# Second feed-forward product: operand ring slots laid out so that one instruction splits left and right together, with the low parts shared by GpSimd and VectorE on alternate steps

A Trainium2 kernel in raw Bass, reviewed for correctness before it was run.

## The reference

~~~python
import jax, jax.numpy as jnp
from jax import lax
import numpy as np
D_MODEL = 1024
BATCH = 1
SEQ = 1024
DEPTH = 1
CHUNK = 64
PLE_DIM = 256
EPS = 1e-6
LRU_WIDTH = D_MODEL // 2
LRU_BLOCKS = 8
LRU_BLOCK = LRU_WIDTH // LRU_BLOCKS
CONV_WIDTH = 4
LRU_C = 8.0
N_Q_HEADS = 8
N_KV_HEADS = 2
HEAD_DIM = 64
Q_GROUP = N_Q_HEADS // N_KV_HEADS
WINDOW = 128
WINDOW_CHUNKS = WINDOW // CHUNK
ATTN_WIDTH = N_Q_HEADS * HEAD_DIM
KV_WIDTH = N_KV_HEADS * HEAD_DIM
MIX_WIDTH = LRU_WIDTH + ATTN_WIDTH
IN_WIDTH = 2 * LRU_WIDTH + ATTN_WIDTH + 2 * KV_WIDTH
D_FF = 4 * D_MODEL
NEG_INF = -1e30
kernel_name = "hymba_rglru_swa_sink_alibi_block"
def rmsnorm(x, g):
    xf = x.astype(jnp.float32)
    y = xf * lax.rsqrt(jnp.mean(xf * xf, axis=-1, keepdims=True) + EPS)
    return (y * g.astype(jnp.float32)).astype(x.dtype)
def causal_depthwise_conv(x, w, b):
    s = x.shape[1]
    xp = jnp.pad(x, ((0, 0), (CONV_WIDTH - 1, 0), (0, 0)))
    out = b
    for k in range(CONV_WIDTH):
        out = out + xp[:, k:k + s] * w[k]
    return out
def _lin_rec_combine(e1, e2):
    a1, b1 = e1
    a2, b2 = e2
    return a1 * a2, a2 * b1 + b2
def rg_lru(x, w_a, b_a, w_i, b_i, lam):
    bsz, s, _ = x.shape
    xb = x.reshape(bsz, s, LRU_BLOCKS, LRU_BLOCK)
    r = jax.nn.sigmoid((jnp.einsum('bsnc,ncd->bsnd', xb, w_a).reshape(bsz, s, LRU_WIDTH) + b_a).astype(jnp.float32))
    ig = jax.nn.sigmoid((jnp.einsum('bsnc,ncd->bsnd', xb, w_i).reshape(bsz, s, LRU_WIDTH) + b_i).astype(jnp.float32))
    log_a = LRU_C * r * jax.nn.log_sigmoid(lam.astype(jnp.float32))
    a = jnp.exp(log_a)
    mult = jnp.sqrt(-jnp.expm1(2.0 * log_a))
    bterm = mult * (ig * x.astype(jnp.float32))
    _, h = lax.associative_scan(_lin_rec_combine, (a, bterm), axis=1)
    return h.astype(x.dtype)
def alibi_slopes(n_heads):
    return jnp.power(2.0, -8.0 * jnp.arange(1, n_heads + 1, dtype=jnp.float32) / n_heads)
def chunk_window_attention(q, k, v, sinks):
    bsz, s = q.shape[:2]
    nc = s // CHUNK
    pad = (WINDOW_CHUNKS - 1) * CHUNK
    kw = WINDOW_CHUNKS * CHUNK
    qc = q.reshape(bsz, nc, CHUNK, N_KV_HEADS, Q_GROUP, HEAD_DIM)
    kp = jnp.pad(k, ((0, 0), (pad, 0), (0, 0), (0, 0))).reshape(bsz, nc + WINDOW_CHUNKS - 1, CHUNK, N_KV_HEADS, HEAD_DIM)
    vp = jnp.pad(v, ((0, 0), (pad, 0), (0, 0), (0, 0))).reshape(bsz, nc + WINDOW_CHUNKS - 1, CHUNK, N_KV_HEADS, HEAD_DIM)
    kb = jnp.concatenate([kp[:, w:w + nc] for w in range(WINDOW_CHUNKS)], axis=2)
    vb = jnp.concatenate([vp[:, w:w + nc] for w in range(WINDOW_CHUNKS)], axis=2)
    scores = jnp.einsum('bcqhgd,bckhd->bhgcqk', qc, kb,
                        preferred_element_type=jnp.float32) * (HEAD_DIM ** -0.5)
    qi = jnp.arange(CHUNK)
    kj = jnp.arange(kw)
    dist = jnp.abs(pad + qi[:, None] - kj[None, :]).astype(jnp.float32)
    slopes = alibi_slopes(N_Q_HEADS).reshape(N_KV_HEADS, Q_GROUP)
    bias = -slopes[:, :, None, None, None] * dist[None, None, None]
    key_pos = jnp.arange(nc)[:, None] * CHUNK - pad + kj[None, :]
    valid = (key_pos >= 0)[None, None, None, :, None, :]
    scores = jnp.where(valid, scores + bias[None], NEG_INF)
    sink = jnp.broadcast_to(sinks.astype(jnp.float32).reshape(1, N_KV_HEADS, Q_GROUP, 1, 1, 1),
                            scores.shape[:-1] + (1,))
    probs = jax.nn.softmax(jnp.concatenate([scores, sink], axis=-1), axis=-1)[..., :kw]
    out = jnp.einsum('bhgcqk,bckhd->bcqhgd', probs.astype(v.dtype), vb)
    return out.reshape(bsz, s, ATTN_WIDTH)
def setup_inputs(seed: int = 0) -> dict:
    key = jax.random.key(seed)
    ks = jax.random.split(key, 24)
    f32 = jnp.float32
    def nrm(k, shape, scale):
        return jax.random.normal(k, shape, f32) * scale
    def gain(k, shape):
        return 1.0 + 0.05 * jax.random.normal(k, shape, f32)
    a0 = jax.random.uniform(ks[10], (DEPTH, LRU_WIDTH), f32, 0.9, 0.999)
    base = a0 ** (1.0 / LRU_C)
    lam = jnp.log(base) - jnp.log1p(-base)
    return {
        "x": nrm(ks[0], (BATCH, SEQ, D_MODEL), 1.0),
        "p": nrm(ks[1], (DEPTH, BATCH, SEQ, PLE_DIM), 1.0),
        "g_mix": gain(ks[2], (DEPTH, D_MODEL)),
        "w_in": nrm(ks[3], (DEPTH, D_MODEL, IN_WIDTH), D_MODEL ** -0.5),
        "w_conv": nrm(ks[4], (DEPTH, CONV_WIDTH, LRU_WIDTH), CONV_WIDTH ** -0.5),
        "b_conv": nrm(ks[5], (DEPTH, LRU_WIDTH), 0.02),
        "w_lru_a": nrm(ks[6], (DEPTH, LRU_BLOCKS, LRU_BLOCK, LRU_BLOCK), LRU_BLOCK ** -0.5),
        "b_lru_a": nrm(ks[7], (DEPTH, LRU_WIDTH), 0.02),
        "w_lru_i": nrm(ks[8], (DEPTH, LRU_BLOCKS, LRU_BLOCK, LRU_BLOCK), LRU_BLOCK ** -0.5),
        "b_lru_i": nrm(ks[9], (DEPTH, LRU_WIDTH), 0.02),
        "lru_lambda": lam,
        "sinks": nrm(ks[11], (DEPTH, N_Q_HEADS), 0.5),
        "g_lru_out": gain(ks[12], (DEPTH, LRU_WIDTH)),
        "g_attn_out": gain(ks[13], (DEPTH, ATTN_WIDTH)),
        "w_out": nrm(ks[14], (DEPTH, MIX_WIDTH, D_MODEL), MIX_WIDTH ** -0.5),
        "g_ffn": gain(ks[15], (DEPTH, D_MODEL)),
        "w_ff1": nrm(ks[16], (DEPTH, D_MODEL, D_FF), D_MODEL ** -0.5),
        "w_ff2": nrm(ks[17], (DEPTH, D_FF, D_MODEL), D_FF ** -0.5),
        "g_ple": gain(ks[18], (DEPTH, D_MODEL)),
        "w_ple_gate": nrm(ks[19], (DEPTH, D_MODEL, D_MODEL), D_MODEL ** -0.5),
        "w_ple_proj": nrm(ks[20], (DEPTH, PLE_DIM, D_MODEL), PLE_DIM ** -0.5),
        "g_final": gain(ks[21], (D_MODEL,)),
    }
def reference(x, p, g_mix, w_in, w_conv, b_conv, w_lru_a, b_lru_a, w_lru_i, b_lru_i,
              lru_lambda, sinks, g_lru_out, g_attn_out, w_out, g_ffn, w_ff1, w_ff2,
              g_ple, w_ple_gate, w_ple_proj, g_final):
    bsz, s, _ = x.shape
    o1 = LRU_WIDTH
    o2 = 2 * LRU_WIDTH
    o3 = o2 + ATTN_WIDTH
    o4 = o3 + KV_WIDTH
    for i in range(DEPTH):
        h = rmsnorm(x, g_mix[i])
        z = h @ w_in[i]
        lx, lg = z[..., :o1], z[..., o1:o2]
        q = z[..., o2:o3].reshape(bsz, s, N_Q_HEADS, HEAD_DIM)
        k = z[..., o3:o4].reshape(bsz, s, N_KV_HEADS, HEAD_DIM)
        v = z[..., o4:].reshape(bsz, s, N_KV_HEADS, HEAD_DIM)
        lx = causal_depthwise_conv(lx, w_conv[i], b_conv[i])
        y_lru = rg_lru(lx, w_lru_a[i], b_lru_a[i], w_lru_i[i], b_lru_i[i], lru_lambda[i])
        y_lru = rmsnorm(y_lru * jax.nn.gelu(lg), g_lru_out[i])
        y_att = rmsnorm(chunk_window_attention(q, k, v, sinks[i]), g_attn_out[i])
        x = x + jnp.concatenate([y_lru, y_att], axis=-1) @ w_out[i]
        h = rmsnorm(x, g_ffn[i])
        x = x + jnp.square(jax.nn.relu(h @ w_ff1[i])) @ w_ff2[i]
        gate = jax.nn.sigmoid(rmsnorm(x, g_ple[i]) @ w_ple_gate[i])
        x = x + gate * (p[i] @ w_ple_proj[i])
    return rmsnorm(x, g_final)
_drawn_inputs = setup_inputs
def setup_inputs(seed=0):
    import zlib
    import numpy as np
    out = dict(_drawn_inputs(seed))
    spreads = {}
    factors = {'b_lru_a': 21.369, 'b_lru_i': 8.0, 'g_ple': 25.929}
    for name, (base, spread) in spreads.items():
        noise = np.random.default_rng([zlib.crc32(name.encode()), seed]).standard_normal(out[name].shape)
        drawn = base * np.exp(spread * noise) if base else spread * noise
        out[name] = __import__('jax').numpy.asarray(drawn.astype(out[name].dtype))
    for name, factor in factors.items():
        out[name] = (out[name] * factor).astype(out[name].dtype)
    return out
~~~

## The kernel before

This version passed the check below.

Parts that the change does not touch are left out, as marked.

~~~python
from contextlib import ExitStack
import numpy as np
import concourse.bass as bass
from concourse import mybir
F32 = mybir.dt.float32
F32R = mybir.dt.float32r
ALU = mybir.AluOpType
ACT = mybir.ActivationFunctionType
AX = mybir.AxisListType
P = 128
SEQ = 1024
D = 1024
KD = D // P
HALF = SEQ // 2
LRU = D // 2
LT = LRU // P
ATT = D // 2
HD = 64
NQ, NKV = 8, 2
CHUNK = 64
KVW = NKV * HD
IN_W = 2 * LRU + ATT + 2 * KVW
FF = 4 * D
PLE = 256
EPS = 1e-6
NEG_INF = -1e30
UNITS = SEQ // (2 * CHUNK)
PAD = CHUNK
PIECE = 2048
HP = PIECE // 2
QP = HP // 2
STAGES = 4
IN_PIECES = IN_W // 256
OUT_PIECES = 4
FF_BLOCK = 256
FF_BLOCKS = FF // FF_BLOCK
GATE_PIECES = D // 256
PARTS = ((0, HALF), (HALF, HALF // 2), (HALF + HALF // 2, HALF // 2))
LAST = len(PARTS) - 1
FF_FIRST = IN_PIECES + OUT_PIECES
GATE_FIRST = FF_FIRST + 2
IN_GROUPS = 4 * IN_PIECES
L_GROUPS = 16
A_GROUPS = 16
L0 = IN_GROUPS
A0 = L0 + L_GROUPS
MAIN_GROUPS = A0 + A_GROUPS
IN_BANKS = 4
OUT_BANKS = 3
A_BANKS = (1, 2, 0, 3)
FIRST_FF = ((1, 2, 0, 3), (4, 5, 1, 2))
GATE_AT = [7, 10, 13, 16]
H_MIX, H_LRU, H_ATT, H_PLE = 0, 16, 24, 32
SS_MIX, SS_LRU, SS_ATT, SS_FFN, SS_PLE, SS_FIN = 0, 2, 4, 6, 8, 10
SQ_TILES = [8, 8, 4, 4, 4, 4, 8, 8, 8, 8] + [12, 4, 4]
SQ_BY = [sum(SQ_TILES[:n + 1]) for n in range(len(SQ_TILES))]
RING = 2
GATE_TOKENS = (PARTS[0], (HALF, HALF), PARTS[1], PARTS[2])
CELLS = [(m, t) for t in (0, 1) for m in range(4)] + [(m, 0) for m in range(4, KD)] + [
    (m, t) for t in (2, 3) for m in range(4, KD)]
LATE_CELLS = [c for c in CELLS if c[1] > 0]
GATE_BANKS = (0, 1, 5, 6)
SP_STORES, ACT_STORES = (slice(0, 2), slice(4, 6)), (slice(2, 4), slice(6, 8))
POOL_OUT, DVE_OUT = (7,), range(7)
LAST_HALVES = PARTS[LAST][1] // P
FIN_BANKS = (4, 5)
RING_FREE = 2
SPLIT_SUMS = (SS_MIX, SS_MIX + 1, SS_ATT, SS_ATT + 1, SS_FFN, SS_PLE, SS_PLE + 1)
PRODUCTS = 7
PLAIN = 2
STEPS = PRODUCTS * FF_BLOCKS
NARROW = STEPS - FF_BLOCKS
SUM_BANKS = (0, 1, 3, 2)
QUADRANTS = (((LT, 0), (0, 0), (LT, 1), (0, 1)), ((LT, 0), (0, 0), (LT, 1)), ((LT, 0), (0, 0)), ((LT, 0), (LT, 1)),
             ((0, 0),), ((LT, 1),), ((0, 1),))
ADDS = [LT * len(q) for q in QUADRANTS]
ADDS_BY = [sum(ADDS[:i + 1]) for i in range(PRODUCTS)]
LATE_SETS = (13, 14, 15)
FF_ORDER = tuple(range(LT, KD)) + tuple(range(LT))
WARM, WARM_END = 9, 7
VEC = {}
# ... lines 82 to 85 left out
NVEC = sum(v.stop - v.start for v in VEC.values())
def build(nc, x, p, vectors, gates_w, w_in, w_out, w_ff1, w_ff2, w_ple_gate, w_ple_proj, alibi, out):
    ctx = ExitStack()
    with ctx:
        KB = 1024
# ... lines 91 to 93 left out
        def sem(name):
            return ctx.enter_context(nc.semaphore(name))
        XT, HH, HL, WH, WL, ST = 0, 32 * KB, 64 * KB, 96 * KB, 112 * KB, 128 * KB
        T, Y, G, Q = 144 * KB, 160 * KB, 176 * KB, 192 * KB
        KV = 208 * KB
# ... lines 99 to 117 left out
        v_second = at("v_second", Y + 12 * KB, [P, SEQ // CHUNK // 2, P])
        prob = at("prob", G, [P, 2, 1024])
        probT = at("probT", G + 8 * KB, [P, 1024])
        bias = at("bias", G + 12 * KB, [P, 512])
        r_ffn = at("r_ffn", ST + 3 * 4 * HP, [P, SEQ])
        raw = ((at("raw00", G, [P, LT, HALF]), at("raw01", T, [P, LT, HALF])),
               (at("raw10", T + 8 * KB, [P, LT, HALF]), at("raw11", Q, [P, LT, HALF])))
        usq = at("usq", KV + 4 * (PAD + SEQ), [P, 2, HALF])
        u22 = at("u22", Y + 12 * KB, [P, 2, HALF])
        w1_raw = (at("w1_raw0", WL + 8 * KB, [P, PIECE]), at("w1_raw1", WL, [P, PIECE]))
        slot_at = (WH + 8 * KB, WH + 12 * KB, ST, ST + 4 * KB, ST + 8 * KB, Y, Y + 4 * KB)
        slot_hi = [at(f"slot_hi{i}", o, [P, LT, P], F32R)[:, :, :] for i, o in enumerate(slot_at)]
        slot_lo = [at(f"slot_lo{i}", o + 2 * KB, [P, LT, P], F32R)[:, :, :] for i, o in enumerate(slot_at)]
        s2_raw = at("s2_raw", slot_at[1] + 2 * KB, [P, LT, P])[:, :, :]
        s4_raw = at("s4_raw", Y + 8 * KB, [P, LT, P])[:, :, :]
        s1_raw = at("s1_raw", Y + 10 * KB, [P, LT, P])[:, :, :]
        w2_set = at("w2_set", WH, [P, 2, D])
        late_set = (at("late_set0", T, [P, 2, D]), at("late_set1", T + 8 * KB, [P, 2, D]), at("late_set2", G, [P, 2, D]))
        ring_at = (WL + 8 * KB, WL, WH + 8 * KB, WH, Y, Y + 8 * KB, Q, Q + 8 * KB)
        left_hi = [at(f"left_hi{i}", o, [P, HALF], F32R) for i, o in enumerate(ring_at)]
        left_lo = [at(f"left_lo{i}", o + 2 * KB, [P, HALF], F32R) for i, o in enumerate(ring_at)]
        left_raw = [at(f"left_raw{i}", o + 2 * KB, [P, HALF]) for i, o in enumerate(ring_at)]
        right_hi = [at(f"right_hi{i}", o + 4 * KB, [P, HALF], F32R) for i, o in enumerate(ring_at)]
        right_lo = [at(f"right_lo{i}", o + 6 * KB, [P, HALF], F32R) for i, o in enumerate(ring_at)]
        right_raw = [at(f"right_raw{i}", o + 6 * KB, [P, HALF]) for i, o in enumerate(ring_at)]
        t_hi = {1: at("t1_hi", G + 8 * KB, [P, LT, HALF], F32R), 2: at("t2_hi", T, [P, LT, HALF], F32R),
                3: h_hi[:, 0:LT, 0:HALF], 4: at("t4_hi", Q + 8 * KB, [P, LT, HALF], F32R)}
        t_lo = {1: at("t1_lo", G, [P, LT, HALF], F32R), 2: at("t2_lo", T + 8 * KB, [P, LT, HALF], F32R),
                3: h_lo[:, 0:LT, 0:HALF], 4: at("t4_lo", Q, [P, LT, HALF], F32R)}
        t_raw = {1: raw[0][0], 2: raw[1][0], 3: at("t3_raw", Y, [P, LT, HALF]), 4: raw[1][1]}
        late = at("late", KV, [P, 2, HALF])
        sq3 = at("sq3", KV, [P, RING, HALF])
        pT = at("pT", T + 8 * KB, [P, 2, SEQ])
        pT_hi = at("pT_hi", T, [P, 2, SEQ], F32R)
        pT_lo = at("pT_lo", T + 8 * KB, [P, 2, SEQ], F32R)
        pw_hi = at("pw_hi", G + 8 * KB, [P, PIECE], F32R)
        pw_lo = at("pw_lo", G, [P, PIECE], F32R)
        pw_raw = at("pw_raw", G, [P, PIECE])
        kept = at("kept", Y, [P, KD, HALF])
        gt = at("gt", Q, [P, 2, HALF])
        r_fin = at("r_fin", KV, [P, SEQ])
        sq2 = at("sq2", Q + 4 * KB, [P, RING, HALF])
        acc2 = at("acc2", KV + 4 * (PAD + SEQ), [P, SEQ])
        total_lo = at("total_lo", T + 4 * KB, [P, SEQ], F32R)
        att_total_hi = at("att_total_hi", T + 12 * KB, [P, SEQ], F32R)
        ffn_total_hi = at("ffn_total_hi", KV, [P, SEQ], F32R)
# ... lines 164 to 182 left out
        bank = [ctx.enter_context(nc.psum_tensor(f"bank{i}", [P, HALF], F32)) for i in range(8)]
# ... lines 184 to 203 left out
            sem(n) for n in ("gelu_done", "vt_read", "exp_done", "pt0_read", "pp_high", "gate_sig", "x_scaled"))
        dve_chain, lam_abs, lam_ready, h_ready, main_free, conv_done, lru_m2, state_done = (
            sem(n) for n in ("dve_chain", "lam_abs", "lam_ready", "h_ready", "main_free", "conv_done", "lru_m2",
                             "state_done"))
        y_done, y_normed, s_read, max_done, den_done, pt1_read, o_read, pads_ready = (
            sem(n) for n in ("y_done", "y_normed", "s_read", "max_done", "den_done", "pt1_read", "o_read",
                             "pads_ready"))
        att_normed, ffn_scaled, ffn_high, ffn_ready = (
            sem(n) for n in ("att_normed", "ffn_scaled", "ffn_high", "ffn_ready"))
        w1_in = (sem("w1_in0"), sem("w1_in1"))
        w1_high, w1_split, s_made, prod_done = (sem(n) for n in ("w1_high", "w1_split", "s_made", "prod_done"))
        w2_in, w2_made, w2_spilled = (sem(n) for n in ("w2_in", "w2_made", "w2_spilled"))
        late_in, late_made = sem("late_in"), sem("late_made")
        p1_read, p5_read, u2_made, c22_made, c12_made, c21_made = (
            sem(n) for n in ("p1_read", "p5_read", "u2_made", "c22_made", "c12_made", "c21_made"))
        u_scaled, u_squared, u_summed = sem("u_scaled"), sem("u_squared"), sem("u_summed")
        spilled_b22, spilled_t12, spilled_b21, spilled_b11 = (
            sem(n) for n in ("spilled_b22", "spilled_t12", "spilled_b21", "spilled_b11"))
        r_banked, step_done = sem("r_banked"), sem("step_done")
        ring_in = [sem(f"ring_in{i}") for i in range(8)]
        left_high, left_ready, right_high, right_ready = (
            sem(n) for n in ("left_high", "left_ready", "right_high", "right_ready"))
        t_made, t_high, t_ready = ({i: sem(f"{n}{i}") for i in (1, 2, 3, 4)} for n in ("t_made", "t_high", "t_ready"))
        fin_diagonal, fin_spread, fin_kept = (sem(n) for n in ("fin_diagonal", "fin_spread", "fin_kept"))
        y_added, pp_ready, gate_scaled, x_gated, fin_ready = (
            sem(n) for n in ("y_added", "pp_ready", "gate_scaled", "x_gated", "fin_ready"))
        def half(hf):
            return slice(hf * HALF, (hf + 1) * HALF)
        def w1_quarter(raw, q):
            return raw[:, :].rearrange("p (k m c) -> p k m c", k=KD, m=2)[:, LT * (q // 2):LT * (q // 2 + 1), q % 2, :]
        def w1_left(raw, i):
            return (w1_quarter(raw, 0), s2_raw, s1_raw, w1_quarter(raw, 1), s4_raw, w1_quarter(raw, 2),
                    w1_quarter(raw, 3))[i]
        def at_block(b, each, more):
            first, reg, step = b
            return each * step * reg + (each * first + more)
        def ring_slot(s):
            return s % 8 if s < NARROW else 4 + s % 4
        def ring_before(s):
            return s - 8 if s < NARROW else s - 4
        def ring_count(s):
            return 32 * (s // 8 + 1 if s < NARROW else NARROW // 8 + (s - NARROW) // 4 + 1)
# ... lines 246 to 263 left out
        def total_rest(eng, n):
            src, hi, lo = total_parts(n)
            eng.wait_ge(total_high, SPLIT_SUMS.index(n) + 1)
            eng.tensor_tensor(lo, src, hi, ALU.subtract).then_inc(total_low, 1)
        def unit_tile(u):
            return ring_tile(sq, SQ_BY[SS_ATT - 1] + u)
# ... lines 270 to 348 left out
        u_b22 = nc.dram_tensor("u_b22", (FF_BLOCKS // 2, 2, P, 2, HALF), F32).ap()
        u_t12 = nc.dram_tensor("u_t12", (FF_BLOCKS // 2, 2, P, 2, HALF), F32).ap()
        u_b21 = nc.dram_tensor("u_b21", (FF_BLOCKS // 2, 2, P, 2, HALF), F32).ap()
        u_b11 = nc.dram_tensor("u_b11", (FF_BLOCKS // 2, 2, P, HALF), F32).ap()
        w2_sums = nc.dram_tensor("w2_sums", (FF_BLOCKS // 2 + 1, 3, P, 2, D), F32).ap()
        block = ctx.enter_context(nc.Block())
        @block.sync
        def _(sp):
# ... lines 357 to 413 left out
            def load_step(s):
# ... lines 415 to 421 left out
                else:
                    k, m = {1: (0, 0), 2: (1, 1), 3: (0, 1), 4: (1, 0)}[i]
                    sp.wait_ge(w2_spilled, 16 * (n + 1))
                    src = w2_sums[(n + 1) // 2, (n + 1) % 2, :, k, m * HALF:(m + 1) * HALF]
                sp.dma_start(left_raw[o][:, :], src).then_inc(ring_in[o], 16)
                if i == 0:
                    sp.wait_ge(spilled_b11, 16 * (n + 1))
# ... lines 429 to 435 left out
                else:
                    sp.wait_ge(spilled_b21, 16 * (n + 1))
                    src = u_b21[g, e, :, 6 - i, :]
                sp.dma_start(right_raw[o][:, :], src).then_inc(ring_in[o], 16)
            spill_b22((0, 0, 1), u_b22[0, 0])
            sp.wait_ge(ff1_done, 4)
# ... lines 442 to 541 left out
        def _(pool):
# ... lines 543 to 548 left out
            def low(s):
# ... lines 550 to 552 left out
                lo, hi = w_lo[:, slot(n), o:o + HP], w_hi[:, slot(n), o:o + HP]
                pool.tensor_tensor(lo, stage[:, s % STAGES, :], hi, ALU.subtract).then_inc(w_split, 1)
            def sums(n, ring, total):
                for i in range(SQ_TILES[n]):
# ... lines 557 to 583 left out
            def w1_prepare(b, e, use):
                raw = w1_raw[e]
                a11, a21, a12, a22 = (w1_quarter(raw, q) for q in range(4))
                def low(i):
                    pool.wait_ge(w1_high, at_block(b, PRODUCTS, i + 1 - 2 * PRODUCTS))
                    pool.tensor_tensor(slot_lo[i], w1_left(raw, i), slot_hi[i], ALU.subtract).then_inc(w1_split, 1)
                if b != (2, 0, 1):
                    pool.wait_ge(w1_split, at_block(b, PRODUCTS, -2 * PRODUCTS))
                pool.wait_ge(w1_in[e], use)
                pool.tensor_tensor(s1_raw, a21, a22, ALU.add).then_inc(s_made, 1)
                pool.wait_ge(s_made, at_block(b, 4, -7))
                pool.tensor_tensor(a21, a11, a21, ALU.subtract).then_inc(s_made, 1)
                low(0)
                if b != (2, 0, 1):
                    pool.wait_ge(prod_done, at_block(b, PRODUCTS, 2 - 3 * PRODUCTS))
                pool.tensor_tensor(s2_raw, s1_raw, a11, ALU.subtract).then_inc(s_made, 1)
                pool.wait_ge(s_made, at_block(b, 4, -5))
                pool.tensor_tensor(s4_raw, a12, s2_raw, ALU.subtract).then_inc(s_made, 1)
                pool.wait_ge(s_made, at_block(b, 4, -4))
                for i in range(1, PRODUCTS):
                    low(i)
            pool.wait_ge(w_split, 2 * FF_FIRST + 3)
            low(2 * FF_FIRST + 3)
            w1_prepare((2, 0, 1), 0, 32)
            with pool.Fori(0, 6) as g:
                w1_prepare((3, g, 2), 1, 32 * g + 32)
                w1_prepare((4, g, 2), 0, 32 * g + 64)
            w1_prepare((15, 0, 1), 1, 32 * 7)
            for s in range(STEPS):
                o = ring_slot(s)
                pool.wait_ge(left_high, s + 1)
                pool.tensor_tensor(left_lo[o][:, :], left_raw[o][:, :], left_hi[o][:, :], ALU.subtract
                                   ).then_inc(left_ready, 1)
                if 76 <= s < 84 and s % 2 == 0:
                    add_square(pool, SS_PLE, (s - 76) // 2, sq3, acc2)
                if 92 <= s < 100 and s % 2 == 0:
                    add_square(pool, SS_PLE, LT + (s - 92) // 2, sq3, acc2)
                if s == 100:
                    total_rest(pool, SS_PLE)
                if s in (102, 104):
                    low(2 * GATE_FIRST + (s == 104))
                if 106 <= s < 110:
                    add_square(pool, SS_PLE + 1, s - 106, sq3, acc2)
            for i in range(LT, KD):
                add_square(pool, SS_PLE + 1, i, sq3, acc2)
            total_rest(pool, SS_PLE + 1)
            def final_add(q):
                m, t, tok, _ = cell(q)
                if m == 0:
                    pool.wait_ge(ss_done, SS_PLE + t + 1)
                pool.wait_ge(sq_done, SQ_BY[SS_FIN - 1] + q + 1)
                pool.wait_ge(sq_used, SQ_BY[SS_FIN - 1] + q)
                dst = acc2[:, tok]
# ... lines 637 to 649 left out
        def _(pe):
# ... lines 651 to 860 left out
                        if k == KD - 1:
                            last.then_inc(ff1_done, 1)
                        if b == 0 and hf == 0 and m == 1 and k == 6:
                            sum_rows(SS_FFN + 1, acc, 7)
            for i in range(PRODUCTS):
                if i < 4:
                    pe.wait_ge(u_scaled, (3, 7, 4, 8)[i])
                if i in (1, 2, 3, 6):
                    pe.wait_ge(t_ready[(0, 2, 1, 3, 0, 0, 4)[i]], LT)
                product(2, i)
            with pe.Fori(3, FF_BLOCKS) as b:
                for i in range(PRODUCTS):
                    if i == 0:
                        pe.wait_ge(u_scaled, 4 * b - 1)
                    elif i < 4:
                        pe.wait_ge((u2_made, c12_made, c21_made)[i - 1], b - 2)
                    product(b, i)
            for s in range(STEPS):
                i, n = s // FF_BLOCKS, s % FF_BLOCKS
                o = ring_slot(s)
                pe.wait_ge(left_ready, s + 1)
                pe.wait_ge(right_ready, s + 1)
                if n == 0 and i == 1:
                    pe.wait_ge(u_summed, 4 * FF_BLOCKS)
                if n == 0 and i >= 2:
                    pe.wait_ge(y_added, ADDS_BY[i - 2])
                for m in range(LT):
                    if s == 0:
                        pe.wait_ge((u_scaled, u2_made, c12_made, c21_made)[m],
                                   4 * FF_BLOCKS - 1 if m == 0 else FF_BLOCKS - PLAIN)
                    last = passes(bank[4 * (i % 2) + SUM_BANKS[m]][:, :], left_hi[o][:, m * P:(m + 1) * P],
                                  left_lo[o][:, m * P:(m + 1) * P], right_hi[o][:, :], right_lo[o][:, :], n == 0,
                                  n == FF_BLOCKS - 1)
                last.then_inc(step_done, 1)
                if s == 107:
                    pe.wait_ge(y_added, ADDS_BY[5])
                    sum_rows(SS_PLE, acc2, 7)
            def gate(q, middle=None):
                m, t, tok, width = cell(q)
                n = GATE_FIRST + m // 2
                if q >= 4:
                    pe.wait_ge(gate_scaled, q - 3)
                elif q >= 2:
                    pe.wait_ge(pp_kept, 4 + q)
                o = bank[GATE_BANKS[q % 4]][:, 0:width]
                for i, k in enumerate(FF_ORDER):
                    if m % 2 == 0 and i == 0:
                        pe.wait_ge(w_split, 2 * n + 2)
# ... lines 909 to 973 left out
        def _(act):
            def high(s):
# ... lines 976 to 978 left out
                hi = w_hi[:, slot(n), o:o + HP]
                act.activation(hi, stage[:, s % STAGES, :], ACT.Copy).then_inc(w_high, 1)
            def stage_count(s):
                return 16 * (s // STAGES + 1)
            def split_high(i, src, scale, k, hf):
# ... lines 984 to 986 left out
                if scale is None:
                    act.activation(dst, src, ACT.Copy).then_inc(h_high, 1)
                else:
                    act.activation(dst, src, ACT.Copy, scale=scale).then_inc(h_high, 1)
            def square(q, ring, src):
                if q >= RING:
# ... lines 993 to 997 left out
            def total_head(n):
                src, hi, _ = total_parts(n)
                act.wait_ge(sq_used, SQ_BY[n])
                act.activation(hi, src, ACT.Copy).then_inc(total_high, 1)
            def root(n, b, dst, width):
                act.wait_ge(ss_done, n + 1)
# ... lines 1004 to 1010 left out
            act.wait_ge(first_w_in, 16)
            act.activation(w_hi[:, 0, 0:QP], stage[:, 0, 0:QP], ACT.Copy).then_inc(first_high, 1)
            act.wait_ge(vec_in, 16)
            def mix_high(k, hf):
# ... lines 1015 to 1023 left out
            act.wait_ge(stage_in[0], 16)
            act.activation(w_hi[:, 0, QP:HP], stage[:, 0, QP:HP], ACT.Copy).then_inc(w_high, 1)
            mix_high(2, 0)
            mix_square(0, 0)
# ... lines 1028 to 1041 left out
            for k in range(KD):
                mix_high(k, 1)
                mix_square(k, 1)
                if k == 1:
                    act.activation(ones_r[:, :], ones[:, :], ACT.Copy).then_inc(ones_ready, 1)
                    total_head(SS_MIX)
            root(SS_MIX, 7, r_mix, D)
# ... lines 1049 to 1052 left out
            def lru_gates(j):
                if j >= 1:
                    act.wait_ge(state_done, j)
                for hf in range(2):
                    for i, (dst, bv) in enumerate(((lru_r, v_ba), (lru_i, v_bi))):
                        act.wait_ge(gates_done, 4 * j + 2 * hf + i + 1)
                        if i == 0:
# ... lines 1060 to 1071 left out
            for g in range(IN_GROUPS):
# ... lines 1073 to 1095 left out
                if 22 <= g < 26:
# ... lines 1097 to 1099 left out
                    v, c = v_win(4 * i)
                    act.activation(v[:, c:c + 4, :], bank[6 + i % 2][:, :].rearrange("p (c d) -> p c d", d=P), ACT.Copy
                                   ).then_inc(vt_read, 1)
            def exps(u):
# ... lines 1104 to 1121 left out
            for u in range(UNITS):
                act.wait_ge(pt_done, 2 * u + 1)
                if u >= 1:
                    act.wait_ge(o_done, u)
                act.activation(probT[:, 0:512], bank[6][:, :], ACT.Copy).then_inc(pt0_read, 1)
                if u == 0:
                    lru_high(1)
                if u == UNITS - 1:
                    act.wait_ge(pt_done, 2 * UNITS)
                    act.activation(probT[:, 512:1024], bank[7][:, :], ACT.Copy).then_inc(pt1_read, 1)
                    att_high(0, (0, 1))
                if u == 1:
# ... lines 1134 to 1156 left out
            def ffn_split(k, hf):
                act.wait_ge(main_free, A0 + 8 * hf + k + 1)
                if k >= LT:
                    act.wait_ge(main_done, A0 + 8 * (hf + 1))
                act.activation(h_hi[:, k, half(hf)], xT[:, k, half(hf)], ACT.Copy, scale=v_ffn[:, k:k + 1]
                               ).then_inc(ffn_high, 1)
            def ffn_scale(k, hf):
                act.wait_ge(main_free, A0 + 8 * hf + k + 1)
                if hf == 1 and k >= LT:
                    act.wait_ge(h_ready, H_PLE)
                act.activation(raw_h(k, hf), xT[:, k, half(hf)], ACT.Copy, scale=v_ffn[:, k:k + 1]
                               ).then_inc(ffn_scaled, 1)
            def ffn_square(k, hf):
# ... lines 1170 to 1229 left out
            def t_high_part(i):
                for k in range(LT):
# ... lines 1232 to 1234 left out
                    if i == 2:
                        act.wait_ge(ffn_ready, KD + k + 1)
                    act.activation(t_hi[i][:, k, :], t_raw[i][:, k, :], ACT.Copy).then_inc(t_high[i], 1)
            def w1_high_part(b, e, use, i):
                if b != (2, 0, 1):
# ... lines 1240 to 1242 left out
                else:
                    act.wait_ge(w1_in[e], use)
                act.activation(slot_hi[i], w1_left(w1_raw[e], i), ACT.Copy).then_inc(w1_high, 1)
            def embedding_high(i):
                if i < 4:
                    act.wait_ge(p_in, 16)
                    act.activation(pT_hi[:, i % 2, half(i // 2)], pT[:, i % 2, half(i // 2)], ACT.Copy
                                   ).then_inc(pp_high, 1)
                else:
                    act.wait_ge(pw_in, 32)
                    o = slice((i - 4) * HP, (i - 3) * HP)
                    act.activation(pw_hi[:, o], pw_raw[:, o], ACT.Copy).then_inc(pw_high, 1)
            def first_bank(b):
                act.wait_ge(prod_done, at_block(b, PRODUCTS, 1 - 2 * PRODUCTS))
                act.wait_ge(u_scaled, at_block(b, 4, 0))
                act.activation(late[:, 1, :], bank[0][:, :], ACT.Copy).then_inc(p1_read, 1)
            def ff_block(b, e, use):
                after = (b[0] + 1, b[1], b[2])
                first_bank(b)
                for i in range(4):
                    w1_high_part(after, e, use, i)
                square_b22(b)
                w1_high_part(after, e, use, 4)
                square_b12(b)
                w1_high_part(after, e, use, 5)
                square_b11(b)
                w1_high_part(after, e, use, 6)
                square_b21(b)
            def step_high(s):
                o = ring_slot(s)
                act.wait_ge(ring_in[o], ring_count(s))
                act.activation(left_hi[o][:, :], left_raw[o][:, :], ACT.Copy).then_inc(left_high, 1)
                act.activation(right_hi[o][:, :], right_raw[o][:, :], ACT.Copy).then_inc(right_high, 1)
            t_high_part(1)
            square_b11((0, 0, 1))
            act.wait_ge(ff1_done, 4)
            act.wait_ge(w_split, 2 * (FF_FIRST + 2))
            w1_high_part((2, 0, 1), 0, 32, 0)
            square_b21((0, 0, 1))
            t_high_part(2)
            for i in range(1, 5):
                w1_high_part((2, 0, 1), 0, 32, i)
            t_high_part(4)
            first_part(1)
            for hf in range(2):
                act.activation(bank[4 + hf][:, :], r_ffn[:, half(hf)], ACT.Copy).then_inc(r_banked, 1)
            t_high_part(3)
            act.wait_ge(t_ready[3], LT)
            for i in range(5, PRODUCTS):
                w1_high_part((2, 0, 1), 0, 32, i)
            square_b11((1, 0, 1))
            square_b21((1, 0, 1))
            with act.Fori(0, 6) as g:
# ... lines 1296 to 1311 left out
            def keep(m):
                act.wait_ge(ple_done, m + 1)
                act.activation(kept[:, m, :], bank[4 + m % 4][:, :], ACT.Copy).then_inc(pp_kept, 1)
            def gate_high(n):
                high(2 * n)
# ... lines 1317 to 1350 left out
            def final_scale(k):
# ... lines 1352 to 1355 left out
                x_k = xT[:, k, tokens(LAST)]
                act.activation(scaled(k), x_k, ACT.Copy, scale=v_fin[:, k:k + 1]).then_inc(x_scaled, 1)
            for q in range(len(CELLS)):
                if q in (14, 17):
# ... lines 1360 to 1383 left out
            act.wait_ge(fin_spread, 2 * LAST_HALVES)
            act.activation(r_fin[:, tokens(LAST)], bank[7][:, 0:PARTS[LAST][1]], ACT.Copy).then_inc(fin_kept, 1)
            for run in ACT_STORES:
                for k in range(run.start, run.stop):
# ... lines 1388 to 1391 left out
        def _(dve):
# ... lines 1393 to 1397 left out
            def split_low(i, src, scale, k, hf):
# ... lines 1399 to 1402 left out
                if scale is None:
                    dve.tensor_tensor(o, src, hi, ALU.subtract).then_inc(h_ready, 1)
                else:
                    dve.scalar_tensor_tensor(out=o, in0=src, scalar=scale, in1=hi, op0=ALU.mult,
                                             op1=ALU.subtract).then_inc(h_ready, 1)
            def w_low(s):
                n, h = place(s)
# ... lines 1410 to 1412 left out
                dve.tensor_tensor(w_lo[:, slot(n), o:o + HP], stage[:, s % STAGES, :], w_hi[:, slot(n), o:o + HP],
                                  ALU.subtract).then_inc(w_split, 1)
            def invert(n, dst):
                dve.wait_ge(rms_done, n + 1)
# ... lines 1417 to 1483 left out
            dve.wait_ge(first_high, 1)
            dve.tensor_tensor(w_lo[:, 0, 0:QP], stage[:, 0, 0:QP], w_hi[:, 0, 0:QP], ALU.subtract
                              ).then_inc(first_low, 1)
            def mix_low(k, hf):
# ... lines 1488 to 1490 left out
            dve.wait_ge(w_high, 1)
            dve.tensor_tensor(w_lo[:, 0, QP:HP], stage[:, 0, QP:HP], w_hi[:, 0, QP:HP], ALU.subtract
                              ).then_inc(w_split, 1)
            mix_low(2, 0)
# ... lines 1495 to 1667 left out
            def ffn_low(k, hf):
                dve.wait_ge(ffn_high, KD * hf + k + 1)
                dve.scalar_tensor_tensor(out=h_lo[:, k, half(hf)], in0=xT[:, k, half(hf)], scalar=v_ffn[:, k:k + 1],
                                         in1=h_hi[:, k, half(hf)], op0=ALU.mult, op1=ALU.subtract
                                         ).then_inc(ffn_ready, 1)
            def ffn_sum(k):
# ... lines 1674 to 1706 left out
            def sum_t3(b):
                dve.wait_ge(u_squared, at_block(b, 4, 2))
                dve.wait_ge(u_squared, at_block(b, 4, 1))
                dve.tensor_tensor(u22[:, 1, :], u22[:, 0, :], bank[6][:, :], ALU.subtract).then_inc(u_summed, 1)
            def sum_t1(b):
                dve.wait_ge(u_squared, at_block(b, 4, 3))
                dve.tensor_tensor(usq[:, 0, :], bank[6][:, :], late[:, 0, :], ALU.subtract).then_inc(u_summed, 1)
            def sum_t2(b):
                dve.wait_ge(u_summed, at_block(b, 4, 1))
                dve.tensor_tensor(usq[:, 1, :], bank[7][:, :], u22[:, 1, :], ALU.add).then_inc(u_summed, 1)
            def sum_t4(b):
                dve.wait_ge(u_squared, at_block(b, 4, 4))
                dve.wait_ge(u_summed, at_block(b, 4, 3))
                dve.tensor_tensor(relu[:, 1, :], bank[6][:, :], usq[:, 1, :], ALU.subtract).then_inc(u_summed, 1)
            def t_make(i, k):
                n11, n12, n21, n22 = (raw[0][1][:, k, :], raw[0][0][:, k, :], raw[1][1][:, k, :], raw[1][0][:, k, :])
                if i == 3:
                    dve.wait_ge(ffn_scaled, LT + k + 1)
                    ins = dve.tensor_tensor(t_raw[3][:, k, :], n22, n12, ALU.subtract)
                elif i == 1:
                    dve.wait_ge(ffn_ready, k + 1)
                    dve.wait_ge(ffn_scaled, KD + k + 1)
                    ins = dve.tensor_tensor(t_raw[1][:, k, :], n12, n11, ALU.subtract)
                elif i == 2:
                    dve.wait_ge(ffn_ready, LT + k + 1)
                    dve.wait_ge(t_made[1], k + 1)
                    ins = dve.tensor_tensor(t_raw[2][:, k, :], n22, t_raw[1][:, k, :], ALU.subtract)
                else:
                    dve.wait_ge(ffn_ready, KD + LT + k + 1)
                    dve.wait_ge(t_made[2], k + 1)
                    ins = dve.tensor_tensor(t_raw[4][:, k, :], n21, t_raw[2][:, k, :], ALU.subtract)
                ins.then_inc(t_made[i], 1)
            def t_low(i, k):
                dve.wait_ge(t_high[i], k + 1)
                dve.tensor_tensor(t_lo[i][:, k, :], t_raw[i][:, k, :], t_hi[i][:, k, :], ALU.subtract
                                  ).then_inc(t_ready[i], 1)
            def relu_scale(c, hf, made):
                dve.scalar_tensor_tensor(out=c, in0=c, scalar=0.0, in1=bank[4 + hf][:, :], op0=ALU.max, op1=ALU.mult
                                         ).then_inc(made, 1)
            def w2_pair(w, i, ready, made, before):
                a11, a21, a12, a22 = (w2_quarter(w, 0, 0), w2_quarter(w, 1, 0), w2_quarter(w, 0, 1),
                                      w2_quarter(w, 1, 1))
                if i == 0:
                    ready()
                    dve.tensor_tensor(a22, a21, a22, ALU.add).then_inc(made, 1)
                    dve.wait_ge(made, before(1))
                    dve.tensor_tensor(a21, a11, a21, ALU.subtract).then_inc(made, 1)
                else:
                    dve.wait_ge(made, before(2))
                    dve.tensor_tensor(a11, a22, a11, ALU.subtract).then_inc(made, 1)
                    dve.wait_ge(made, before(3))
                    dve.tensor_tensor(a12, a12, a11, ALU.subtract).then_inc(made, 1)
            def hidden(b, sums=True, last=False):
                u2, c22, c12, c11, c21 = late[:, 1, :], u22[:, 0, :], usq[:, 0, :], late[:, 0, :], relu[:, 0, :]
# ... lines 1761 to 1767 left out
                product_over(1)
                dve.wait_ge(p1_read, at_block(b, 1, -1))
                dve.tensor_tensor(u2, bank[1][:, :], u2, ALU.add).then_inc(u2_made, 1)
                product_over(2)
                dve.wait_ge(u2_made, at_block(b, 1, -1))
                dve.wait_ge(spilled_b22, at_block(b, 16, 0))
                dve.tensor_tensor(c22, bank[3][:, :], u2, ALU.add).then_inc(p5_read, 1)
                if sums:
                    set_sums(1)
                product_over(3)
                dve.wait_ge(p5_read, at_block(b, 1, -1))
                dve.tensor_tensor(c22, bank[2][:, :], c22, ALU.add).then_inc(c22_made, 1)
                dve.wait_ge(c22_made, at_block(b, 1, -1))
                relu_scale(c22, 0, u_scaled)
                product_over(4)
                dve.wait_ge(spilled_t12, at_block(b, 16, 0))
                dve.tensor_tensor(c12, bank[3][:, :], u2, ALU.add).then_inc(c12_made, 1)
                dve.wait_ge(c12_made, at_block(b, 1, -1))
                relu_scale(c12, 0, u_scaled)
                if last:
                    right_low(0)
                    right_low(1)
                sum_t3(b)
                product_over(5)
                dve.wait_ge(spilled_b11, at_block(b, 16, 0))
                dve.scalar_tensor_tensor(out=c11, in0=bank[0][:, :], scalar=0.0, in1=r_ffn[:, half(1)], op0=ALU.max,
                                         op1=ALU.mult).then_inc(u_scaled, 1)
                if last:
                    right_low(2)
                sum_t1(b)
                sum_t2(b)
                product_over(6)
                dve.wait_ge(spilled_b21, at_block(b, 16, 0))
                dve.tensor_tensor(c21, bank[2][:, :], u2, ALU.add).then_inc(c21_made, 1)
                dve.wait_ge(c21_made, at_block(b, 1, -1))
                relu_scale(c21, 1, u_scaled)
                sum_t4(b)
            def right_low(s):
                o = ring_slot(s)
                dve.wait_ge(right_high, s + 1)
                dve.tensor_tensor(right_lo[o][:, :], right_raw[o][:, :], right_hi[o][:, :], ALU.subtract
                                  ).then_inc(right_ready, 1)
            def product_add(i, j):
                (base, hf), m = QUADRANTS[i][j // LT], j % LT
                if j == 0:
                    step_over(dve, FF_BLOCKS * (i + 1) - 1)
                    if i:
                        dve.wait_ge(y_added, ADDS_BY[i - 1])
                dst = xT[:, base + m, half(hf)]
                dve.tensor_tensor(dst, bank[4 * (i % 2) + SUM_BANKS[m]][:, :], dst, ALU.add).then_inc(y_added, 1)
            def embedding_low(i):
                if i < 4:
                    k, hf = i % 2, i // 2
                    dve.wait_ge(pp_high, i + 1)
                    dve.tensor_tensor(pT_lo[:, k, half(hf)], pT[:, k, half(hf)], pT_hi[:, k, half(hf)],
                                      ALU.subtract).then_inc(pp_ready, 1)
                else:
                    o = slice((i - 4) * HP, (i - 3) * HP)
                    dve.wait_ge(pw_high, i - 3)
                    dve.tensor_tensor(pw_lo[:, o], pw_raw[:, o], pw_hi[:, o], ALU.subtract).then_inc(pw_ready, 1)
            def ple_low(i, hf):
                k = FF_ORDER[i]
# ... lines 1830 to 1849 left out
                for k in range(LT):
                    t_low(i, k)
            first_relu(1, 1)
            first_relu(1, 0)
            for k in range(LT):
                t_low(4, k)
            sum_t3((1, 0, 1))
            for k in range(LT):
                t_low(3, k)
            first_relu(1, 2)
            first_relu(1, 3)
            sum_t1((1, 0, 1))
            sum_t2((1, 0, 1))
            sum_t4((1, 0, 1))
            dve.wait_ge(r_banked, 2)
            hidden((2, 0, 1), False)
            with dve.Fori(3, FF_BLOCKS - 1) as b:
                hidden((0, b, 1))
            hidden((FF_BLOCKS - 1, 0, 1), True, True)
            for s in range(3, STEPS):
                right_low(s)
                i, n = s // FF_BLOCKS - 1, s % FF_BLOCKS - 4
                if i >= 0 and 0 <= n < ADDS[i] // 2:
                    product_add(i, 2 * n)
                    product_add(i, 2 * n + 1)
                if 13 <= s < 19:
                    k = (s - 13) // 2
                    w2_pair(late_set[k], (s - 13) % 2, lambda: dve.wait_ge(late_in, 96), late_made, lambda c: 4 * k + c)
                if 42 <= s < 48:
                    embedding_low(s - 42)
                if 75 <= s < 83 and s % 2 == 1:
                    ple_low((s - 75) // 2, 0)
                if 91 <= s < 99 and s % 2 == 1:
                    ple_low(LT + (s - 91) // 2, 0)
                if 105 <= s < 109:
                    ple_low(s - 105, 1)
                if s in (109, 110):
                    w_low(2 * GATE_FIRST + 2 + s - 109)
            for j in range(LT):
                product_add(PRODUCTS - 1, j)
            for i in range(LT, 6):
# ... lines 1891 to 1968 left out
def kernel(**inputs):
# ... lines 1970 to 1982 left out
    gates_w = np.zeros((P, 2, LT, P), np.float32)
    for i, n in enumerate(("w_lru_a", "w_lru_i")):
        for j in range(LT):
            for b in range(2):
# ... lines 1987 to 2006 left out
    dist = np.abs(CHUNK + np.tile(np.arange(CHUNK), 2)[:, None] - np.arange(2 * CHUNK)[None, :])
# ... lines 2008 to 2010 left out
    args = {n: nc.dram_tensor(f"in_{n}", a.shape, mybir.dt.from_np(a.dtype), kind="ExternalInput").ap()
            for n, a in arrays.items()}
    out = nc.dram_tensor("out_x", (D, SEQ), F32, kind="ExternalOutput").ap()
# ... lines 2014 to 2017 left out
~~~

## The change

Each of the 112 steps of the second feed-forward product needs its left and right operands split into a high and a low float32r part. The change places the two raw halves side by side in each 8 KB ring slot, and the two high halves likewise. ScalarE then makes both high parts with one 1024-wide copy, and one subtraction makes both low parts. GpSimd takes the even steps and VectorE the odd ones, which halves the instruction count and leaves TensorE one wait per step.

~~~diff
--- before.py
+++ after.py
@@ -134,13 +134,16 @@
         w2_set = at("w2_set", WH, [P, 2, D])
         late_set = (at("late_set0", T, [P, 2, D]), at("late_set1", T + 8 * KB, [P, 2, D]), at("late_set2", G, [P, 2, D]))
         ring_at = (WL + 8 * KB, WL, WH + 8 * KB, WH, Y, Y + 8 * KB, Q, Q + 8 * KB)
         left_hi = [at(f"left_hi{i}", o, [P, HALF], F32R) for i, o in enumerate(ring_at)]
-        left_lo = [at(f"left_lo{i}", o + 2 * KB, [P, HALF], F32R) for i, o in enumerate(ring_at)]
-        left_raw = [at(f"left_raw{i}", o + 2 * KB, [P, HALF]) for i, o in enumerate(ring_at)]
-        right_hi = [at(f"right_hi{i}", o + 4 * KB, [P, HALF], F32R) for i, o in enumerate(ring_at)]
+        left_lo = [at(f"left_lo{i}", o + 4 * KB, [P, HALF], F32R) for i, o in enumerate(ring_at)]
+        left_raw = [at(f"left_raw{i}", o + 4 * KB, [P, HALF]) for i, o in enumerate(ring_at)]
+        right_hi = [at(f"right_hi{i}", o + 2 * KB, [P, HALF], F32R) for i, o in enumerate(ring_at)]
         right_lo = [at(f"right_lo{i}", o + 6 * KB, [P, HALF], F32R) for i, o in enumerate(ring_at)]
         right_raw = [at(f"right_raw{i}", o + 6 * KB, [P, HALF]) for i, o in enumerate(ring_at)]
+        both_hi = [at(f"both_hi{i}", o, [P, 2 * HALF], F32R) for i, o in enumerate(ring_at)]
+        both_lo = [at(f"both_lo{i}", o + 4 * KB, [P, 2 * HALF], F32R) for i, o in enumerate(ring_at)]
+        both_raw = [at(f"both_raw{i}", o + 4 * KB, [P, 2 * HALF]) for i, o in enumerate(ring_at)]
         t_hi = {1: at("t1_hi", G + 8 * KB, [P, LT, HALF], F32R), 2: at("t2_hi", T, [P, LT, HALF], F32R),
                 3: h_hi[:, 0:LT, 0:HALF], 4: at("t4_hi", Q + 8 * KB, [P, LT, HALF], F32R)}
         t_lo = {1: at("t1_lo", G, [P, LT, HALF], F32R), 2: at("t2_lo", T + 8 * KB, [P, LT, HALF], F32R),
                 3: h_lo[:, 0:LT, 0:HALF], 4: at("t4_lo", Q, [P, LT, HALF], F32R)}
@@ -220,10 +223,9 @@
         spilled_b22, spilled_t12, spilled_b21, spilled_b11 = (
             sem(n) for n in ("spilled_b22", "spilled_t12", "spilled_b21", "spilled_b11"))
         r_banked, step_done = sem("r_banked"), sem("step_done")
         ring_in = [sem(f"ring_in{i}") for i in range(8)]
-        left_high, left_ready, right_high, right_ready = (
-            sem(n) for n in ("left_high", "left_ready", "right_high", "right_ready"))
+        both_high, even_ready, odd_ready = (sem(n) for n in ("both_high", "even_ready", "odd_ready"))
         t_made, t_high, t_ready = ({i: sem(f"{n}{i}") for i in (1, 2, 3, 4)} for n in ("t_made", "t_high", "t_ready"))
         fin_diagonal, fin_spread, fin_kept = (sem(n) for n in ("fin_diagonal", "fin_spread", "fin_kept"))
         y_added, pp_ready, gate_scaled, x_gated, fin_ready = (
             sem(n) for n in ("y_added", "pp_ready", "gate_scaled", "x_gated", "fin_ready"))
@@ -610,11 +612,12 @@
                 w1_prepare((4, g, 2), 0, 32 * g + 64)
             w1_prepare((15, 0, 1), 1, 32 * 7)
             for s in range(STEPS):
                 o = ring_slot(s)
-                pool.wait_ge(left_high, s + 1)
-                pool.tensor_tensor(left_lo[o][:, :], left_raw[o][:, :], left_hi[o][:, :], ALU.subtract
-                                   ).then_inc(left_ready, 1)
+                if s % 2 == 0:
+                    pool.wait_ge(both_high, s + 1)
+                    pool.tensor_tensor(both_lo[o][:, :], both_raw[o][:, :], both_hi[o][:, :], ALU.subtract
+                                       ).then_inc(even_ready, 1)
                 if 76 <= s < 84 and s % 2 == 0:
                     add_square(pool, SS_PLE, (s - 76) // 2, sq3, acc2)
                 if 92 <= s < 100 and s % 2 == 0:
                     add_square(pool, SS_PLE, LT + (s - 92) // 2, sq3, acc2)
@@ -877,10 +880,9 @@
                     product(b, i)
             for s in range(STEPS):
                 i, n = s // FF_BLOCKS, s % FF_BLOCKS
                 o = ring_slot(s)
-                pe.wait_ge(left_ready, s + 1)
-                pe.wait_ge(right_ready, s + 1)
+                pe.wait_ge((even_ready, odd_ready)[s % 2], s // 2 + 1)
                 if n == 0 and i == 1:
                     pe.wait_ge(u_summed, 4 * FF_BLOCKS)
                 if n == 0 and i >= 2:
                     pe.wait_ge(y_added, ADDS_BY[i - 2])
@@ -1270,10 +1272,9 @@
                 square_b21(b)
             def step_high(s):
                 o = ring_slot(s)
                 act.wait_ge(ring_in[o], ring_count(s))
-                act.activation(left_hi[o][:, :], left_raw[o][:, :], ACT.Copy).then_inc(left_high, 1)
-                act.activation(right_hi[o][:, :], right_raw[o][:, :], ACT.Copy).then_inc(right_high, 1)
+                act.activation(both_hi[o][:, :], both_raw[o][:, :], ACT.Copy).then_inc(both_high, 1)
             t_high_part(1)
             square_b11((0, 0, 1))
             act.wait_ge(ff1_done, 4)
             act.wait_ge(w_split, 2 * (FF_FIRST + 2))
@@ -1784,30 +1785,27 @@
                 dve.tensor_tensor(c12, bank[3][:, :], u2, ALU.add).then_inc(c12_made, 1)
                 dve.wait_ge(c12_made, at_block(b, 1, -1))
                 relu_scale(c12, 0, u_scaled)
                 if last:
-                    right_low(0)
-                    right_low(1)
+                    odd_low(1)
                 sum_t3(b)
                 product_over(5)
                 dve.wait_ge(spilled_b11, at_block(b, 16, 0))
                 dve.scalar_tensor_tensor(out=c11, in0=bank[0][:, :], scalar=0.0, in1=r_ffn[:, half(1)], op0=ALU.max,
                                          op1=ALU.mult).then_inc(u_scaled, 1)
-                if last:
-                    right_low(2)
                 sum_t1(b)
                 sum_t2(b)
                 product_over(6)
                 dve.wait_ge(spilled_b21, at_block(b, 16, 0))
                 dve.tensor_tensor(c21, bank[2][:, :], u2, ALU.add).then_inc(c21_made, 1)
                 dve.wait_ge(c21_made, at_block(b, 1, -1))
                 relu_scale(c21, 1, u_scaled)
                 sum_t4(b)
-            def right_low(s):
+            def odd_low(s):
                 o = ring_slot(s)
-                dve.wait_ge(right_high, s + 1)
-                dve.tensor_tensor(right_lo[o][:, :], right_raw[o][:, :], right_hi[o][:, :], ALU.subtract
-                                  ).then_inc(right_ready, 1)
+                dve.wait_ge(both_high, s + 1)
+                dve.tensor_tensor(both_lo[o][:, :], both_raw[o][:, :], both_hi[o][:, :], ALU.subtract
+                                  ).then_inc(odd_ready, 1)
             def product_add(i, j):
                 (base, hf), m = QUADRANTS[i][j // LT], j % LT
                 if j == 0:
                     step_over(dve, FF_BLOCKS * (i + 1) - 1)
@@ -1866,9 +1864,10 @@
             with dve.Fori(3, FF_BLOCKS - 1) as b:
                 hidden((0, b, 1))
             hidden((FF_BLOCKS - 1, 0, 1), True, True)
             for s in range(3, STEPS):
-                right_low(s)
+                if s % 2:
+                    odd_low(s)
                 i, n = s // FF_BLOCKS - 1, s % FF_BLOCKS - 4
                 if i >= 0 and 0 <= n < ADDS[i] // 2:
                     product_add(i, 2 * n)
                     product_add(i, 2 * n + 1)
~~~

## The check

The check is the build for the chip, then a run in the instruction-level simulator with its race detector on. The run must end, and the outputs must be finite and agree with the reference within bounds. The ways it can end:

A. it passes
B. a data race: two accesses to the same memory (SBUF, PSUM or DRAM) that nothing orders, a PSUM bank conflict among them
C. a semaphore race: a wait that different increments can meet, or an increment or clear that is not ordered with a wait and can change what the wait sees
D. deadlock or hang: instructions wait on each other for ever, whether the build finds the cycle, the simulator stops, or the run times out
E. NaN or inf turns up in an output or on the way
F. wrong values: finite, but they differ from the reference by more than the check allows
G. a read of memory that was never written or still holds another tile's data, or an access out of bounds
H. the build refuses the kernel: no space, an operand or instruction that the hardware rules do not allow, or a check of the builder such as low-precision accumulation
I. the chip stops the program with an error

## The review, before the run

**Slot layout.** `HALF` is 512 fp32, or 2 KB. The new offsets are left_hi +0, right_hi +2 KB, left raw/lo +4 KB and right raw/lo +6 KB. `both_hi` covers +0..4 KB, and `both_lo` and `both_raw` cover +4..8 KB. The views match what `passes` reads, and the last slot ends at Q + 16 KB = 208 KB, where KV begins.

**First use of each slot (least trust).** The slots lie over buffers of the hidden phase, and some SP waits are not shown. Two chunks change writer. At +2 KB the writer was a DMA and is now ScalarE. ScalarE writes only after `act.wait_ge(ring_in[o], ring_count(s))`, so it inherits SP's ordering.

At +4 KB the writer was ScalarE and is now the left DMA, so SP alone must cover the old owner. The right DMA at +6 KB already needed that cover. Between the two DMAs, the visible wait for i = 0 is `spilled_b11`, on an early block. Old owners at +4 KB and +6 KB:
- Slots 0 and 1: the second half of `w1_raw`, quarters 2 and 3 at both offsets.
- Slot 2: `slot_hi[1]` and `slot_lo[1]`, both read by product 1.
- Slot 3: two quarters of `w2_set`. Its spill appears to be one DMA, at 16 per set.
- Slot 4: `slot_hi[6]` and `slot_lo[6]`, both read by product 6.
- Slot 5: `u22[:, 0]` and `u22[:, 1]`. `spilled_b22` rises by 16 per block, so one DMA reads both. `sum_t3`, which reads half 0, precedes `sum_t2` on VectorE.
- Slots 6 and 7: rows of `t4_lo` and `t4_hi`, all read by product 6.

In every slot the +4 KB owner finishes no later than the +6 KB owner.

**Slot reuse.** ScalarE's write reaches TensorE through `both_high`, then GpSimd or VectorE, then `even_ready` or `odd_ready`. The refill follows `step_done` of `ring_before(s)`. At the narrowing, step 96 takes slot 4 after step 92, and the count goes from 384 to 416.

**Counts.** `both_high` is s+1 after step s. GpSimd makes 56 `even_ready` increments, for s = 0..110. VectorE makes one in `hidden(last)` for s = 1 and 55 in the loop for s = 3..111. TensorE waits for `s // 2 + 1`, which gives 1 at s = 0 and 1, and 56 at s = 110 and 111. Each semaphore has one incrementing engine, and no shown use of the removed names remains.

**PSUM.** TensorE no longer hears from VectorE on even steps, but bank reuse has its own waits. At s = 0 it waits for `u_scaled` 63 (bank 0) and 14 each of `u2_made` (bank 1), `c12_made` (bank 3) and `c21_made` (bank 2). At s = 16 it waits for `u_summed` 64. Later products wait for `y_added`.

**Deadlock.** In the last block `odd_low(1)` needs `both_high` 2, while the old `right_low(1)` needed `right_high` 2, and both come after the same ScalarE step. If VectorE blocks at even s, GpSimd still lets TensorE reach s. If it blocks at odd s, step s is already split. GpSimd's side work at s = 107 and 109 follows the low parts of 106 and 108, so TensorE reaches as far as before. The lookahead is no worse.

**Work that lost a wait.** On even steps VectorE runs `product_add`, `w2_pair`, `embedding_low`, `ple_low` and `w_low`. The shown ones wait for their own producers: `step_over`, `late_in`, `pp_high` or `pw_high`. The same kind of wait is expected in the parts not shown.

**Numerics and rules.** The subtraction and float32r outputs are unchanged. `both_lo` overwrites `both_raw` at identical addresses, as the old halves did. All operands are in SBUF and start at partition 0, so the Trainium skill's VectorE page on inputs in different quadrants does not apply. One residue is that TensorE reads `left_hi`, while its bytes are written through `both_hi`. That matters only if a builder check follows tensor names rather than addresses.

Chances: A 0.90, B 0.04, C 0.01, D 0.015, E 0.003, F 0.01, G 0.007, H 0.013, I 0.002.
Forecast: A.

## The result

The version read memory that it had not written, or went out of bounds.

~~~text
RuntimeError: Attempt to read data for sbuf tensor both_raw0_166 (id: 123) accessed memory that's potentially conflicting with
  - left_raw0_118 (line 93, 
~~~

## The repair

A later version passed the same check. Against the failing version:

~~~diff
--- before.py
+++ after.py
@@ -128,27 +128,23 @@
         slot_at = (WH + 8 * KB, WH + 12 * KB, ST, ST + 4 * KB, ST + 8 * KB, Y, Y + 4 * KB)
         slot_hi = [at(f"slot_hi{i}", o, [P, LT, P], F32R)[:, :, :] for i, o in enumerate(slot_at)]
         slot_lo = [at(f"slot_lo{i}", o + 2 * KB, [P, LT, P], F32R)[:, :, :] for i, o in enumerate(slot_at)]
         s2_raw = at("s2_raw", slot_at[1] + 2 * KB, [P, LT, P])[:, :, :]
         s4_raw = at("s4_raw", Y + 8 * KB, [P, LT, P])[:, :, :]
         s1_raw = at("s1_raw", Y + 10 * KB, [P, LT, P])[:, :, :]
         w2_set = at("w2_set", WH, [P, 2, D])
         late_set = (at("late_set0", T, [P, 2, D]), at("late_set1", T + 8 * KB, [P, 2, D]), at("late_set2", G, [P, 2, D]))
         ring_at = (WL + 8 * KB, WL, WH + 8 * KB, WH, Y, Y + 8 * KB, Q, Q + 8 * KB)
-        left_hi = [at(f"left_hi{i}", o, [P, HALF], F32R) for i, o in enumerate(ring_at)]
-        left_lo = [at(f"left_lo{i}", o + 4 * KB, [P, HALF], F32R) for i, o in enumerate(ring_at)]
-        left_raw = [at(f"left_raw{i}", o + 4 * KB, [P, HALF]) for i, o in enumerate(ring_at)]
-        right_hi = [at(f"right_hi{i}", o + 2 * KB, [P, HALF], F32R) for i, o in enumerate(ring_at)]
-        right_lo = [at(f"right_lo{i}", o + 6 * KB, [P, HALF], F32R) for i, o in enumerate(ring_at)]
-        right_raw = [at(f"right_raw{i}", o + 6 * KB, [P, HALF]) for i, o in enumerate(ring_at)]
         both_hi = [at(f"both_hi{i}", o, [P, 2 * HALF], F32R) for i, o in enumerate(ring_at)]
         both_lo = [at(f"both_lo{i}", o + 4 * KB, [P, 2 * HALF], F32R) for i, o in enumerate(ring_at)]
         both_raw = [at(f"both_raw{i}", o + 4 * KB, [P, 2 * HALF]) for i, o in enumerate(ring_at)]
+        left_hi, left_lo, left_raw = ([b[:, 0:HALF] for b in both] for both in (both_hi, both_lo, both_raw))
+        right_hi, right_lo, right_raw = ([b[:, HALF:] for b in both] for both in (both_hi, both_lo, both_raw))
         t_hi = {1: at("t1_hi", G + 8 * KB, [P, LT, HALF], F32R), 2: at("t2_hi", T, [P, LT, HALF], F32R),
                 3: h_hi[:, 0:LT, 0:HALF], 4: at("t4_hi", Q + 8 * KB, [P, LT, HALF], F32R)}
         t_lo = {1: at("t1_lo", G, [P, LT, HALF], F32R), 2: at("t2_lo", T + 8 * KB, [P, LT, HALF], F32R),
                 3: h_lo[:, 0:LT, 0:HALF], 4: at("t4_lo", Q, [P, LT, HALF], F32R)}
         t_raw = {1: raw[0][0], 2: raw[1][0], 3: at("t3_raw", Y, [P, LT, HALF]), 4: raw[1][1]}
         late = at("late", KV, [P, 2, HALF])
         sq3 = at("sq3", KV, [P, RING, HALF])
         pT = at("pT", T + 8 * KB, [P, 2, SEQ])
         pT_hi = at("pT_hi", T, [P, 2, SEQ], F32R)
~~~

## Which parts matter

Each of these was run through the same check:

- only the part of the repair at lines 146 to 146 (from `t_hi = {1: at("t1_hi", G + 8 * KB, [P, LT, HALF], F32R), 2: at("t2_hi"`) of the failing version: passed the check

## Why

**The fault.** Each ring slot's raw bytes have two sets of names, declared as separate tensors. `left_raw` and `right_raw` are declared at `o + 4 * KB` and `o + 6 * KB`. The new `both_raw` is declared at `o + 4 * KB` with twice the width. The addresses agree, but the simulator gives bytes to the tensor through which they were last written. For the copies, subtractions and matmuls of these steps, it refuses a read through another tensor.

The loads were left as they were: `sp.dma_start(left_raw[o][:, :], src).then_inc(ring_in[o], 16)` and its `right_raw` twin. ScalarE now reads the same bytes through `act.activation(both_hi[o][:, :], both_raw[o][:, :], ACT.Copy)`.

**Order of events.**
- For slot 0 the two DMAs land, and the bytes belong to `left_raw0` and `right_raw0`.
- `ring_in[0]` reaches 32, and `act.wait_ge(ring_in[o], ring_count(s))` passes.
- The copy reads `both_raw0`, a tensor through which nothing was ever written. The tool names that pair: `both_raw0_166` against `left_raw0_118`.

The numeric suffixes fit two declarations. From `left_raw0` to `both_raw0` lie six lists of eight tensors, 48 in all, and 118 + 48 = 166.

The only readers of `both_raw0` are ScalarE in `step_high` and GpSimd in the subtraction. GpSimd waits for `both_high`, which the copy raises, so the copy at s = 0 comes first. The message as printed does not name the instruction.

**Two more pairs of the same kind.** ScalarE writes `both_hi`, while TensorE reads `left_hi` and `right_hi`. GpSimd and VectorE write `both_lo`, while TensorE reads `left_lo` and `right_lo`. By the same rule these reads should be refused too. The run stopped earlier, so that is not run.

**Why the earlier version passed.** It also aliased tensors: `left_lo` lay over `left_raw`. But every shown reader of a ring slot used the name of the last writer. The DMA wrote `left_raw`, and ScalarE and GpSimd read it. GpSimd wrote `left_lo`, and TensorE read that.

**The repair.** Two added lines make the narrow names slices of the wide tensors:

`left_hi, left_lo, left_raw = ([b[:, 0:HALF] for b in both] for both in (both_hi, both_lo, both_raw))`

and the `right_*` line with `b[:, HALF:]`. The DMAs now write halves of `both_raw`, so ScalarE reads through the tensor that owns the bytes. TensorE likewise reads halves of `both_hi` and `both_lo`.

The run of parts decides what matters. The part at line 146 of the failing version is the insertion of these two lines before `t_hi`. Alone, with the six old `at(...)` lists still in place, it passed. Deleting those lists is therefore tidying. Declaring overlapping tensors was harmless; writing through one and reading through another was the fault.

No byte address, wait or increment changes between the failing and the repaired version. The repair corrects the declaration of which tensor owns the bytes, with the check still on. It does not alter the program's data flow.

**Not settled.** The message is cut after its first conflicting tensor, so whether it lists `right_raw0` is unseen. The two added lines were run only together. Rebinding only the `raw` names is not run.

## On a chip

Only the checker objects, as far as the code shows: the slices address exactly the bytes of the old tensors, and the repaired version keeps every wait. The Trainium skill's "SBUF — State Buffer" page says that an operand is a start address with steps and counts, so a tensor name has no place in it; no chip run is shown.

## The review in hindsight

The review came within a line of the cause and dismissed it: "One residue is that TensorE reads `left_hi`, while its bytes are written through `both_hi`. That matters only if a builder check follows tensor names rather than addresses." It left open whether a check goes by tensor name, but thought only of the builder. The simulator's refusal of reads of bytes that belong to another tensor is not mentioned, and G got 0.007.

It also named only one of the three pairs. "The views match what `passes` reads" compared offsets and not declarations. The pair that failed lies earlier in the chain: `sp.dma_start(left_raw[o][:, :], src)` writes, and `both_raw[o][:, :]` is read in `step_high`. No shown line writes `both_raw`, although ScalarE, GpSimd and VectorE all read it. A search for its writers would have found that before any run.

The work on slot offsets, semaphore counts and reuse holds up. The repaired version changes none of those and passes.

## What to carry to other kernels

When a change adds a wider or narrower tensor over addresses that already have names, list the tensor each instruction writes through and the tensor each later reader names. Equal offsets and a correct semaphore are not enough for a simulator that tracks which tensor owns the bytes. Where the dtype allows, declare one tensor and take the parts as slices of it; in the ring slots shown, separately declared overlays passed where each read used the name last written. Renaming orders nothing, so the waits between writer and reader must still be checked.
